# A change to a kernel

A Trainium2 kernel in raw Bass. Each change is traced through the code before it is run; then its result is given, and at the end why.

## The inputs

From the reference program:

~~~python
D_MODEL = 1024
BATCH = 1
SEQ = 2048
DEPTH = 1
SSM_HEADS = 16
SSM_HEAD_DIM = 64
SSM_INNER = SSM_HEADS * SSM_HEAD_DIM
SSM_GROUPS = 4
SSM_HEADS_PER_GROUP = SSM_HEADS // SSM_GROUPS
SSM_STATE = 128
SSM_CONV = 4
SSM_CHUNK = 128
SSM_CONV_DIM = SSM_INNER + 2 * SSM_GROUPS * SSM_STATE
ATTN_HEAD_DIM = 64
ATTN_SLOTS = 8
ATTN_PATTERNS = ((128, 1), (512, 4), (2048, 16))
ATTN_GROUPS = len(ATTN_PATTERNS)
ATTN_Q_WIDTH = ATTN_GROUPS * ATTN_SLOTS * ATTN_HEAD_DIM
ATTN_KV_WIDTH = ATTN_SLOTS * ATTN_HEAD_DIM
ATTN_BLOCK = 128
SC_WIDTH = 512
SC_CONV = 3
N_BRANCH = 3
NORM_EPS = 1e-6
SPLITS = (
    SSM_INNER,
    SSM_CONV_DIM,
    SSM_HEADS,
    ATTN_Q_WIDTH,
    ATTN_KV_WIDTH,
    ATTN_KV_WIDTH,
    ATTN_KV_WIDTH,
    SC_WIDTH,
    SC_WIDTH,
    SC_WIDTH,
    SC_WIDTH,
    N_BRANCH * D_MODEL,
)
IN_WIDTH = sum(SPLITS)
SPLIT_OFFSETS = tuple(int(o) for o in np.cumsum(SPLITS)[:-1])
kernel_name = "hybrid_ssd_dilated_attn_shortconv"
def setup_inputs(seed: int = 0) -> dict:
    key = jax.random.key(seed)
    ks = jax.random.split(key, 16)
    def nrm(k, shape, scale):
        return jax.random.normal(k, shape, jnp.float32) * scale
    x = nrm(ks[0], (BATCH, SEQ, D_MODEL), 1.0)
    norm_pre = 1.0 + nrm(ks[1], (DEPTH, D_MODEL), 0.05)
    norm_post = 1.0 + nrm(ks[2], (DEPTH, D_MODEL), 0.05)
    w_in = nrm(ks[3], (DEPTH, D_MODEL, IN_WIDTH), D_MODEL ** -0.5)
    ssm_conv_w = nrm(ks[4], (DEPTH, SSM_CONV, SSM_CONV_DIM), SSM_CONV ** -0.5)
    ssm_conv_b = nrm(ks[5], (DEPTH, SSM_CONV_DIM), 0.01)
    dt0 = jnp.exp(jax.random.uniform(ks[6], (DEPTH, SSM_HEADS), jnp.float32,
                                     math.log(1e-3), math.log(1e-1)))
    dt_bias = dt0 + jnp.log(-jnp.expm1(-dt0))
    a_log = jnp.log(jax.random.uniform(ks[7], (DEPTH, SSM_HEADS), jnp.float32, 1.0, 16.0))
    d_skip = 1.0 + nrm(ks[8], (DEPTH, SSM_HEADS), 0.05)
    ssm_norm = 1.0 + nrm(ks[9], (DEPTH, SSM_INNER), 0.05)
    sc_conv_w = nrm(ks[10], (DEPTH, SC_CONV, SC_WIDTH), SC_CONV ** -0.5)
    p_ssm = nrm(ks[11], (DEPTH, SSM_INNER, D_MODEL), SSM_INNER ** -0.5)
    p_attn = nrm(ks[12], (DEPTH, ATTN_KV_WIDTH, D_MODEL), ATTN_KV_WIDTH ** -0.5)
    p_sc = nrm(ks[13], (DEPTH, SC_WIDTH, D_MODEL), SC_WIDTH ** -0.5)
    w_out = nrm(ks[14], (DEPTH, D_MODEL, D_MODEL), D_MODEL ** -0.5)
    return {"x": x, "norm_pre": norm_pre, "norm_post": norm_post, "w_in": w_in,
            "ssm_conv_w": ssm_conv_w, "ssm_conv_b": ssm_conv_b, "dt_bias": dt_bias,
            "a_log": a_log, "d_skip": d_skip, "ssm_norm": ssm_norm, "sc_conv_w": sc_conv_w,
            "p_ssm": p_ssm, "p_attn": p_attn, "p_sc": p_sc, "w_out": w_out}
def setup_inputs(seed=0):
    import zlib
    import numpy as np
    out = dict(_drawn_inputs(seed))
    spreads = {}
    factors = {'ssm_conv_b': 6.037, 'd_skip': 9.164}
    for name, (base, spread) in spreads.items():
        noise = np.random.default_rng([zlib.crc32(name.encode()), seed]).standard_normal(out[name].shape)
        drawn = base * np.exp(spread * noise) if base else spread * noise
        out[name] = __import__('jax').numpy.asarray(drawn.astype(out[name].dtype))
    for name, factor in factors.items():
        out[name] = (out[name] * factor).astype(out[name].dtype)
    return out
~~~

## The kernel

This version passes the check below. Parts that the changes do not touch are left out, as marked.

~~~python
import itertools
from contextlib import ExitStack
import concourse.bass as bass
from concourse import mybir
F32 = mybir.dt.float32
F32R = mybir.dt.float32r
ALU = mybir.AluOpType
ACT = mybir.ActivationFunctionType
P = 128
SEQ, DM = 2048, 1024
KC = DM // P
TILES = SEQ // P
BANK = 512
SPANS = SEQ // BANK
HEADS, HDIM, GROUPS, STATE = 16, 64, 4, 128
SSM = HEADS * HDIM
HALF = SEQ // 2
GW = SSM // GROUPS
SLOTS, PATTERNS = 8, ((128, 1), (512, 4), (2048, 16))
KV = SLOTS * HDIM
PAIR = 2 * HDIM
OUT_W = HDIM + 1
# ... lines 23 to 43 left out
    def sem(self, name):
        return self.stack.enter_context(self.nc.semaphore(name))
# ... lines 46 to 53 left out
def matmul_by_columns(pe, out, lhs_t, rhs, start, stop):
    for at in (slice(0, P // 2), slice(P // 2, P)):
        last = pe.matmul(out[at], lhs_t[:, at], rhs, start=start, stop=stop, tile_position=(0, at.start))
    return last
def transpose_by_columns(pe, out, of, ident):
    for at in (slice(0, P // 2), slice(P // 2, P)):
        last = pe.transpose(out[at], of[:, at], ident, tile_position=(0, at.start))
# ... lines 61 to 78 left out
    first = {"z": C_Z, "xbc": C_XBC, "q": C_Q, "kv": C_Q + 3 * KV, "g": C_G, "gates": C_MERGE}[kind]
# ... lines 80 to 103 left out
def projection_stage(nc, w, d, kept, wt, v, v_all, ident, eps, spare, keep, last_stored):
    BPREP, TSTEP, DT, CHAIN = 1, 9, (41, 44), 46
    with ExitStack() as stack:
# ... lines 107 to 123 left out
        w_hi, w_lo = wt["w_hi"], wt["w_lo"]
# ... lines 125 to 154 left out
        stored = cleared_sems("p_stored", 4)
# ... lines 156 to 177 left out
        def wait_stage(eng, u, slot):
            n = stores_before(u, slot)
            if n:
                eng.wait_ge(stored[slot], 16 * n)
# ... lines 182 to 184 left out
        def sum_out(dve, u, m, n, a, b):
            kind, i, _ = SETS[u]
            to = out_block(u, m, n)
            if kind == "kv" and i < KV // PAIR // 2:
                ordered = lambda ap: ap.rearrange("p (b i r) -> p b i r", r=RUNS, i=P // RUNS)
                to, a, b = in_runs(to), ordered(a), ordered(b)
            return dve.tensor_tensor(to, a, b, ALU.add)
        with nc.Block() as block:
            @block.sync
            def _(sp):
# ... lines 195 to 199 left out
                def store_set(u):
                    kind, i, half = SETS[u]
                    tokens = slice(half * HALF, (half + 1) * HALF)
                    if kind == "q":
                        for part in range(2):
                            for m in range(2):
# ... lines 206 to 212 left out
                                for sl in range(2):
                                    to = d["qs"][tile, sl, part * HDIM:(part + 1) * HDIM].rearrange("p (r m) -> p r m", r=r)
                                    sp.dma_start(to[:, :, half * n:(half + 1) * n], stage[sl * HDIM:(sl + 1) * HDIM, slot
                                                                                          ].rearrange("p (r m) -> p r m", r=r)
                                                 ).then_inc(stored[slot], 16)
                    elif kind == "sc":
                        if i % 2:
                            sp.wait_ge(post_made, before(u, posted_by_dve) + 2)
                            sp.dma_start(d["y_sc"][i // 2, :, tokens], stage[:, u % 2 * 2]).then_inc(stored[u % 2 * 2], 16)
                    else:
                        for m in range(2):
# ... lines 224 to 228 left out
                            sp.dma_start(d[kind][2 * i + m, :, tokens], stage[:, slot]
                                         ).then_inc(stored[slot] if u < NSETS - 1 else last_stored, 16)
# ... lines 231 to 245 left out
                for u in range(NSETS):
# ... lines 247 to 259 left out
                    if BPREP <= u < BPREP + 8:
                        j = u - BPREP
                        for k in range(2):
                            to = d["h"][2 * (j // 4) + k].rearrange("p (c t) -> p c t", c=4)
# ... lines 264 to 283 left out
                    if u == 2:
# ... lines 285 to 293 left out
                        for to, of in ((bias_b, "dt_bias"), (alog_b, "a_log"), (v["dskip"], "d_skip")):
                            sp.dma_start(to[:], w[of][0:1, :].to_broadcast([P, HEADS])).then_inc(consts_loaded, 16)
# ... lines 296 to 309 left out
                    if u == NSETS - 2:
                        last = TURN + sum(n for _, n in SECOND_HALF[:4])
                        for slot in range(4):
                            sp.wait_ge(stored[slot], 16 * stores_before(last, slot))
# ... lines 314 to 324 left out
                for slot in range(4):
                    sp.wait_ge(stored[slot], 16 * stores_before(NSETS - 1, slot))
# ... lines 327 to 329 left out
            def _(pool):
# ... lines 331 to 336 left out
                def lo(u, k):
                    pool.wait_ge(hi_made, PRODUCTS * (u - 1) + k + 1)
                    tt(w_lo[:, k], weight(u, k), w_hi[:, k], ALU.subtract).then_inc(w_made, 1)
# ... lines 340 to 348 left out
                def first_set():
                    a11, a12, a21, a22 = (raw[m][:, 4 * k:4 * k + 4].rearrange("p c n -> p (c n)")
                                          for m in range(2) for k in range(2))
                    def split(k):
                        pool.tensor_copy(w_hi[:, k], weight(0, k)).then_inc(first_hi, 1)
                        pool.wait_ge(first_hi, k + 1)
                        tt(w_lo[:, k], weight(0, k), w_hi[:, k], ALU.subtract).then_inc(w_made, 1)
# ... lines 356 to 395 left out
            def _(pe):
# ... lines 397 to 411 left out
                def dt_product(half):
                    pe.wait_ge(dtw_made, 4)
                    for n, terms in enumerate((((0, 0), (4, 4)), ((8, 5), (0, 3)))):
                        for first, k in terms:
                            for c in range(4):
                                for part in range(2):
                                    for r in range(2):
                                        rows = slice(64 * r, 64 * r + 64)
# ... lines 420 to 479 left out
            def _(act):
# ... lines 481 to 521 left out
                def split_weight(u, k):
# ... lines 523 to 527 left out
                    act.activation(w_hi[:, k], weight(u, k), ACT.Copy).then_inc(hi_made, 1)
# ... lines 529 to 610 left out
            def _(dve):
# ... lines 612 to 711 left out
                for u in range(NSETS):
# ... lines 713 to 789 left out
                    if u - 1 in DT:
# ... lines 791 to 793 left out
                        rows = t0[:, half * TILES // 2 * HEADS:(half + 1) * TILES // 2 * HEADS].rearrange(
# ... lines 795 to 799 left out
                        tt(rows, both[:, 1], rows, ALU.add).then_inc(dt_made, 1)
# ... lines 801 to 846 left out
def load_keys(sp, d, k_raw, pair, sl, loaded):
    for half in range(2):
        sp.dma_start(k_raw[HDIM * half:HDIM * (half + 1)], d["kv"][pair, HDIM * sl:HDIM * (sl + 1)]).then_inc(loaded, 16)
def ssd_gates_stage(nc, w, d, h, wt, v, ident, eps, spare, keep, first):
    PAIRS, UNITS, ITEMS = TILES // 2, 3 * DM // P, 6
    raw = wt["raw"]
    w_hi, w_lo = (wt[n][:].rearrange("p k n -> p (k n)")[:, :3 * DM].rearrange("p (s c n) -> p s c n", s=3, c=KC)
                  for n in ("w_hi", "w_lo"))
    dt, cs, ecs, elast, wdec, tri, dskip = (v[n] for n in ("dt", "cs", "ecs", "elast", "wdec", "tri", "dskip"))
    with ExitStack() as stack:
# ... lines 857 to 859 left out
        x_tok, xdec, xd, sdec, state, yg, y, yn = (
# ... lines 861 to 873 left out
        ps_y = s.ps("s_psy", [P, 2, 2, GW])
# ... lines 875 to 884 left out
        stored, carried = first["y_out"], s.sem("s_carried")
        raw_loaded, w_hi_made, g_stored = s.sem("s_raw_loaded"), s.sem("s_whi_r"), first["g_stored"]
        y_made = s.sem("s_y_made")
# ... lines 888 to 903 left out
        with nc.Block() as block:
            @block.sync
            def _(sp):
# ... lines 907 to 923 left out
                def chunks(i, last):
                    for k in range(2):
                        c = 2 * i + k
                        if last and k:
                            sp.wait_ge(y_made, 4 * c + 8)
                            sp.dma_start(wt["work"][:, 0], d["kv"][SLOTS // 2]).then_inc(first["v"], 16)
                            sp.wait_ge(z_transposed, c + 1)
                            sp.dma_start(spare[:, :SEQ].bitcast(F32), d["qs"][0, 0]).then_inc(first["q0"], 16)
                        if not (last and k):
                            sp.wait_ge(y_made, 4 * c + 8)
# ... lines 934 to 941 left out
                        if last and k:
                            sp.wait_ge(y_made, 4 * c + 12)
# ... lines 944 to 948 left out
                        sp.dma_start(d["y_ssm"][:, :, bass.ds(c * P, P)].rearrange("b p t -> p b t"), y_out[:]
                                     ).then_inc(stored, 16)
# ... lines 951 to 953 left out
                with sp.Fori(0, PAIRS - 1) as i:
                    chunks(i, False)
                sp.wait_ge(first["kv_stored"], 32)
                chunks(PAIRS - 1, True)
            @block.gpsimd
            def _(pool):
                def split(u, slot):
                    pool.wait_ge(raw_loaded, 16 * u - 16)
                    wait_alone(pool, item_made, 2 * u, carried)
                    pool.tensor_copy(w_hi[:, slot], raw[:, 0]).then_inc(w_hi_made, 1)
                    pool.wait_ge(w_hi_made, u)
                    pool.tensor_tensor(w_lo[:, slot], raw[:, 0], w_hi[:, slot], ALU.subtract).then_inc(w_made, 1)
                def chunks(i, last):
                    for k in range(2):
# ... lines 968 to 973 left out
                        pool.tensor_tensor(heads(sdec[:]), heads(state[:]), spread(elast[:, at], HEADS), ALU.mult
# ... lines 975 to 988 left out
                pool.memset(state[:], 0.0).then_inc(state_made, 1)
                with pool.Fori(0, PAIRS - 1) as i:
                    chunks(i, False)
                chunks(PAIRS - 1, True)
            @block.tensor
            def _(pe):
                pe.sem_inc(y_made, 8)
                pe.sem_inc(update_made, 1)
                pe.sem_inc(item_made, 4)
                flat_y = ps_y[:].rearrange("p b a q -> p b (a q)")
                with pe.Fori(0, PAIRS) as i:
                    for k in range(2):
                        c = 2 * i + k
                        b_t, c_t = xbc_t[:, k, 8:12], xbc_t[:, k, 12:16]
                        def gates(half):
# ... lines 1004 to 1009 left out
                            for b in range(4 * part, 4 * part + 4):
                                hi, lo = (h[:, 2 * (j % 2) + b // 4, q, b % 4] for q in range(2))
                                pe.matmul(acc[:], w_hi[:, slot, b], hi, start=b == 0, stop=False)
                                pe.matmul(acc[:], w_hi[:, slot, b], lo, start=False, stop=False)
                                last = pe.matmul(acc[:], w_lo[:, slot, b], hi, start=False, stop=b == KC - 1)
                            if part == 1:
                                last.then_inc(item_made, 1)
                        def group(g):
                            pe.wait_ge(mix_made, 4 * c + g + 3)
                            pe.wait_ge(y_taken, 4 * c + g + 1)
# ... lines 1020 to 1027 stand in the diff
                            last = pe.transpose(ps_x[:, b * P:(b + 1) * P], xbc_t[:, k, b], ident[:])
                        last.then_inc(x_transposed, 1)
                        pe.wait_ge(out_taken, 2 * c + 1)
                        for g in range(GROUPS):
                            last = pe.transpose(ps_m[:, g * P:(g + 1) * P], b_t[:, g], ident[:])
                        last.then_inc(b_transposed, 1)
                        pe.wait_ge(out_taken, 2 * c + 2)
                        for g in range(GROUPS):
                            last = pe.matmul(ps_m[:, BANK + g * P:BANK + (g + 1) * P], b_t[:, g], c_t[:, g],
# ... lines 1037 to 1056 left out
                        for g in range(GROUPS):
                            last = pe.matmul(ps_m[:, g * GW:(g + 1) * GW], b_tok[:, g * P:(g + 1) * P],
                                             xdec[:, g * GW:(g + 1) * GW], start=True, stop=True)
# ... lines 1060 to 1069 left out
            def _(act):
# ... lines 1071 to 1073 left out
                act.sem_inc(stored, 16)
                act.sem_inc(item_taken, 1)
                act.sem_inc(loaded[0], 16)
                act.activation(w_hi[:, 1], raw[:, 0], ACT.Copy).then_inc(w_hi_made, 1)
# ... lines 1078 to 1093 left out
                def chunks(i, last_pair):
                    for k in range(2):
# ... lines 1096 to 1113 left out
                        for g in range(GROUPS):
                            at = slice(g * GW, (g + 1) * GW)
# ... lines 1116 to 1118 left out
                        act.activation(std[:], ss[:], ACT.Sqrt, bias=eps[:], scale=1.0 / GW).then_inc(std_made, 1)
# ... lines 1120 to 1122 left out
                        act.wait_ge(stored, 16 * c + 16)
# ... lines 1124 to 1129 left out
                with act.Fori(0, PAIRS - 1) as i:
                    chunks(i, False)
                chunks(PAIRS - 1, True)
            @block.vector
            def _(dve):
# ... lines 1135 to 1139 left out
                dve.tensor_tensor(w_lo[:, 1], raw[:, 0], w_hi[:, 1].bitcast(F32), ALU.subtract).then_inc(w_made, 1)
                dve.wait_ge(norm_loaded, 16)
                tt, stt = dve.tensor_tensor, dve.scalar_tensor_tensor
                with dve.Fori(0, PAIRS) as i:
                    for k in range(2):
# ... lines 1145 to 1149 left out
                        def combine(g):
                            dve.wait_ge(decay_made, 4 * c + g + 3)
                            dve.wait_ge(y_made, 4 * c + g + 7)
                            tt(mix[:, g % 2], fall[:, g % 2], cbm[:, g].unsqueeze(1).to_broadcast([P, 4, P]),
                               ALU.mult).then_inc(mix_made, 1)
                        def take(g):
                            at = slice(g * GW, (g + 1) * GW)
                            dve.wait_ge(y_made, 4 * c + g + 9)
# ... lines 1158 to 1160 left out
                            tt(y[:, at], ps_y[:, g % 2, 0], y[:, at], ALU.add).then_inc(y_taken, 1)
# ... lines 1162 to 1177 left out
                        tt(state[:], ps_m[:], sdec[:], ALU.add).then_inc(state_made, 1)
# ... lines 1179 to 1199 left out
FIRST_Y, FIRST_W, W_AHEAD, W_SPLIT = 4, 12, 5, 3
N_ATT, N_GT = 2 * 3 * (SLOTS // 2) * (PAIR + 4), KV // P * 2 * P
def first_y_hi(spare, c):
    return spare[:, c * HALF:(c + 1) * HALF]
def attention_stage(nc, w, d, ident, raw, y_lo, work, spare, first, split, att_all, handed, att_stored):
    NB, PAIRS = TILES, SLOTS // 2
# ... lines 1206 to 1208 left out
    NS, NV = len(steps), 12
    SPAN = NB // 2
    ALL = NS * PAIRS
    FIRST = NV // 3
    stores = [1, dil[1], 1]
    v_at = {at + n + NS * i: (i + (g == 0), g, n) for i in range(PAIRS) for g, at in ((1, 0), (2, SPAN), (0, 4 * SPAN + 4))
            for n in range(NV // 3) if i + (g == 0) < PAIRS}
# ... lines 1216 to 1218 left out
    turn_of = {x: n for n, x in enumerate(turns)}
    v_turns = [x for x in turns if x[0] == "v"]
    with ExitStack() as stack:
# ... lines 1222 to 1227 left out
        v_tok = s.sb("a_vt", [P, 3, NB, 2 * OUT_W])
# ... lines 1229 to 1232 left out
        probs_t = s.sb("a_probst", [P, 4, 4, P])
        y_at = {ALL - SPAN * 2 + 2 + 4 * (c % 2) + SPAN * (c // 2): c for c in range(FIRST_Y)}
        att_rest = att_all[:].rearrange("p (g b q) -> p g b q", g=2, b=NB)
        att = [s.sb("a_att", [P, NB, PAIR + 4])[:], att_rest[:, 0], att_rest[:, 1]]
        ps_s = s.ps("a_pss", [P, 2, 2, 2 * P])
        ps_t = s.ps("a_pst", [P, 4, 4, P])
        ps_o = s.ps("a_pso", [P, 2, 4, P])
# ... lines 1240 to 1252 left out
        stored = att_stored
# ... lines 1254 to 1267 left out
        def evacuate(eng, parity, copy, j):
# ... lines 1269 to 1271 left out
            g, sl, b = steps[j % NS]
            if width(g, b) == width(g, b + 1) == 2 * P:
                copy(probs_t[:, j % 4], ps_t[:, n % 4]).then_inc(t_taken[parity], 1)
            elif width(g, b + 1) == P:
                copy(probs_t[:, j % 4, 1::2], ps_t[:, n % 4, 1::2]).then_inc(t_taken[parity], 1)
            else:
                copy(probs_t[:, j % 4, 1:], ps_t[:, n % 4, 1:]).then_inc(t_taken[parity], 1)
        def evacuate_v(eng, parity, copy, which):
# ... lines 1280 to 1283 left out
            copy(v_tok[:, g, quarter * 4:quarter * 4 + 4].rearrange("p b (s q) -> p b s q", q=OUT_W)[:, :, :, :HDIM],
# ... lines 1285 to 1289 left out
        def split_hi(act, unit, sl):
            act.wait_ge(k_loaded, 32 * unit + 32)
            act.wait_ge(s_made, NS + NS // 2 * (unit - 1))
            act.activation(k_hi[:, sl], k_raw, ACT.Copy).then_inc(k_hi_made, 1)
# ... lines 1294 to 1301 left out
        def split_lo(pool, unit, sl):
            pool.wait_ge(k_hi_made, unit + FIRST)
            pool.tensor_tensor(k_lo[:, sl], k_raw, k_hi[:, sl].bitcast(F32), ALU.subtract).then_inc(k_made, 1)
# ... lines 1305 to 1312 left out
        with nc.Block() as block:
            @block.sync
            def _(sp):
                def load_k(pair, sl, unit):
                    sp.wait_ge(k_made, unit + FIRST)
                    load_keys(sp, d, k_raw, pair, sl, k_loaded)
                def load_q(pair, sl, unit, g):
                    sp.wait_ge(s_made, scored(unit, g))
                    sp.dma_start(q_s[g].bitcast(F32), d["qs"][4 * g + pair, sl]).then_inc(q_loaded[g], 16)
                def store(i, g):
                    sp.wait_ge(o_taken, 24 * i + 12 + 4 * g + 6)
                    to = d["att"][g, :, i:i + 1]
                    for r in range(stores[g]):
                        if g == 1:
                            n = NB // dil[1]
                            sp.dma_start(to.rearrange("(n p r) o q -> r p n (o q)", p=P, r=dil[1])[r],
                                         att[g][:, r * n:(r + 1) * n]
# ... lines 1330 to 1337 stand in the diff
                    sp.wait_ge(k_made, 2 * PAIRS + FIRST)
                    for c in range(4):
                        sp.dma_start(first_sc(work, c), d["y_sc"][c, :, :HALF]).then_inc(handed["sc_loaded"], 16)
                    sp.wait_ge(handed["w"], 1)
                    load_weights_of(sp, w, raw, 1, (0, 1), handed["raw_loaded"])
                load_q(0, 0, 0, 2)
                for i in range(PAIRS):
                    load_k(i, 1, 2 * i + 1)
                    load_q(i, 1, 2 * i + 1, 0)
                    if i + 1 < PAIRS:
# ... lines 1348 to 1351 left out
                    if i + 1 < PAIRS:
# ... lines 1353 to 1356 left out
                    for g in range(3):
                        if i + 1 < PAIRS:
# ... lines 1359 to 1362 left out
                sp.wait_ge(stored[0], 16 * stores[0] * (PAIRS + 1))
            @block.gpsimd
            def _(pool):
                pool.sem_inc(k_made, 1)
                pool.memset(v_tok[:].rearrange("p g b (s q) -> p (g b s) q", q=OUT_W)[:, :, HDIM:], 1.0
# ... lines 1368 to 1383 left out
                for i in range(PAIRS):
                    split_lo(pool, 2 * i + 1, 1)
                    if i + 1 < PAIRS:
                        order_values(pool, i + 1)
                        split_lo(pool, 2 * i + 2, 0)
                pool.wait_ge(handed["w_hi"], 1)
                pool.tensor_tensor(next_w_lo, raw[:, :FIRST_W], next_w_hi.bitcast(F32), ALU.subtract).then_inc(handed["w"], 1)
                for c in range(FIRST_Y):
                    pool.wait_ge(handed["y_hi"], c + 1)
                    pool.tensor_tensor(y_lo[c], y_lo[c].bitcast(F32), first_y_hi(spare, c).bitcast(F32), ALU.subtract
                                       ).then_inc(handed["y0"], 1)
            @block.tensor
            def _(pe):
# ... lines 1397 to 1413 left out
                def score(j):
                    g, sl, b = steps[j % NS]
                    unit = 2 * (j // NS) + sl
# ... lines 1417 to 1420 left out
                    if unit == 0 and g == 0:
                        pe.wait_ge(k_made, 2 + (b + 1) * FIRST // NB)
                    pe.wait_ge(masked, j + 1)
                    bank = ps_s[:, j % 2].rearrange("p e k -> p (e k)")
                    for e in range(2):
# ... lines 1426 to 1428 left out
                        for k, first in ((k_hi, True), (k_lo, False)):
                            keys = keys_of(k[:, sl], g, r, (m + 1) * P - n, n)
# ... lines 1431 to 1433 left out
                def turn(j):
                    g, sl, b = steps[j % NS]
# ... lines 1436 to 1443 left out
                def output(j):
                    g, sl, b = steps[j % NS]
                    n = turn_of["p", j]
                    if sl == 0 and b == 0:
                        for quarter in (2, 3):
                            v = turn_of["v", j // NS, g, quarter]
                            pe.wait_ge(t_taken[v % 2], v // 2 + 3)
                    pe.wait_ge(t_taken[n % 2], n // 2 + 3)
                    if j % 2 == 0:
                        pe.wait_ge(o_taken, j // 2 + 1)
# ... lines 1454 to 1462 stand in the diff
                for j in range(ALL + 4):
                    if j < ALL:
                        score(j)
                    if j in v_at:
# ... lines 1467 to 1473 stand in the diff
                act.sem_inc(exped, 4)
                act.sem_inc(t_taken[1], 2)
                copy = lambda to, of: act.activation(to, of, ACT.Copy)
                for n in range(FIRST):
                    split_first_hi(act, n)
                    if n % 2:
                        evacuate_v(act, 1, copy, (0, 0, n))
                for j in range(ALL + 2):
                    if j < ALL:
                        g, sl, b = steps[j % NS]
                        act.wait_ge(masked, j + 3)
                        act.wait_ge(p_turned, j + 1)
                        for e in range(2):
                            n = width(g, b + e)
                            last = act.activation(probs[:, j % 4, e, 2 * P - n:], scores[:, j % 4, e, 2 * P - n:],
                                                  ACT.Exp, bias=att[g][:, b + e, 2 * OUT_W + sl:2 * OUT_W + sl + 1],
# ... lines 1490 to 1492 left out
                        if j % (NS // 2) == SPAN + 2 and unit < 2 * PAIRS:
                            split_hi(act, unit, unit % 2)
                    if j == ALL - 20:
                        act.wait_ge(next_loaded, 160)
                        act.wait_ge(s_made, NS + NS // 2 * (2 * PAIRS - 1))
                        copy(next_w_hi, raw[:, :FIRST_W]).then_inc(handed["w_hi"], 1)
                    if j in y_at:
                        c = y_at[j]
                        act.wait_ge(s_made, scored(2 * PAIRS, c * HALF // SEQ))
                        copy(first_y_hi(spare, c), y_lo[c].bitcast(F32)).then_inc(handed["y_hi"], 1)
# ... lines 1503 to 1507 left out
            def _(dve):
# ... lines 1509 to 1511 left out
                for g in range(3):
                    dve.sem_inc(stored[g], 16 * stores[g])
# ... lines 1514 to 1519 left out
                for j in range(ALL + 5):
                    if j < ALL:
                        g, sl, b = steps[j % NS]
                        if j % SPAN == 0:
                            dve.wait_ge(stored[g], 16 * stores[g] * (j // NS + 1))
                        dve.wait_ge(exped, j + 1)
                        dve.wait_ge(s_made, j + 1 + NS)
                        for e in range(2):
                            n = width(g, b + e)
                            last = dve.tensor_tensor_reduce(
                                out=scores[:, j % 4, e, 2 * P - n:], in0=ps_s[:, j % 2, e, 2 * P - n:],
                                in1=bands[g][:, 2 * P - n:], scale=-HDIM ** -0.5, scalar=-NEG, op0=ALU.add, op1=ALU.min,
                                accum_out=att[g][:, b + e, 2 * OUT_W + sl:2 * OUT_W + sl + 1])
# ... lines 1533 to 1537 left out
                    if j >= 6 and j % 2 == 0:
                        grp = j // 2 - 3
                        g, sl, b = steps[2 * grp % NS]
                        dve.wait_ge(o_made, 2 * grp + 6)
                        dve.tensor_copy(att[g][:, b:b + 4, sl * OUT_W:(sl + 1) * OUT_W], ps_o[:, grp % 2, :, :OUT_W]
# ... lines 1543 to 1545 left out
def merge_branches_stage(nc, w, d, ident, raw, y_lo_of_ssd, work, spare, split_keys, att_all, total_odd, acc,
                         handed, att_stored, stored, out_ahead, parts):
    NM, UNITS, LATE, FULL, SECOND, SSM_N = DM // P, 20, 4, 8, 12, 8
    with ExitStack() as stack:
        s = Scope(nc, stack)
        y_hi_of_rest, y_lo_of_rest = s.sb("b_yhi", [P, 12, HALF], F32R), s.sb("b_ylo", [P, 8, HALF], F32R)
        y_hi = [first_y_hi(spare, c) for c in range(FIRST_Y)] + [y_hi_of_rest[:, c] for c in range(12)]
        w_hi, w_lo = (x[:].rearrange("p k (c n) -> p k c n", n=P) for x in split_keys)
        att = att_all[:, :N_ATT].rearrange("p (t g a q) -> p t g a q", t=2, g=3, q=PAIR + 4)
# ... lines 1555 to 1558 left out
        top = s.sb("b_top", [P, 2, SLOTS])
        low = s.sb("b_low", [P, 2, 3, SLOTS])
        ex = s.sb("b_ex", [P, 2, 3, SLOTS])
        den = s.sb("b_den", [P, 2, SLOTS])
# ... lines 1563 to 1572 left out
        partial_loaded, raw_loaded = s.sems("b_partial_loaded", 2), handed["raw_loaded"]
        w_hi_made, w_made, y_hi_made, y0_made = (handed[n] for n in ("w_hi", "w", "y_hi", "y0"))
# ... lines 1575 to 1584 left out
        def halves(t, g):
            return att[:, t, g, :, :2 * OUT_W].rearrange("p a (s q) -> p a s q", q=OUT_W)[:, :, :, :HDIM]
        def whole(t):
            return att[:, t, 1, :, :PAIR].rearrange("p a (s q) -> p a s q", q=HDIM)
        def share(t, g):
            return ex[:, t, g].rearrange("p (a s) -> p a s", s=2).unsqueeze(3).to_broadcast([P, SLOTS // 2, 2, HDIM])
# ... lines 1591 to 1601 left out
        with nc.Block() as block:
            @block.sync
            def _(sp):
                def load_weights(first, u, branches=None):
                    m = u - (0 if first == 0 else LATE if first < SECOND else SECOND)
                    for br, (_, p, at, n) in enumerate(BRANCHES):
                        if branches is not None and br not in branches:
                            continue
                        if chunks_of(first).start <= at < chunks_of(first).stop:
                            sp.wait_ge(w_made, LATE if first == LATE else LATE + 2 + br if branches is not None else u)
                            to = raw_of(u if first == LATE else 0, slice(at, at + n))
                            sp.dma_start(to, w[p][0, :, bass.ds(m * P, P)].rearrange("(c p) n -> p c n", p=P)
# ... lines 1614 to 1624 left out
                def load_att(pair):
# ... lines 1626 to 1628 left out
                    for g in (0, 2, 1):
                        if g == 1:
                            sp.wait_ge(turned, pair + 1)
                        sp.dma_start(att[:, :, g].rearrange("p t a q -> p t (a q)"),
                                     d["att"][g, pair * 2 * P:(pair + 1) * 2 * P].rearrange("(t p) a q -> p t (a q)", p=P)
                                     ).then_inc(att_loaded, 16)
                def load_late(u):
                    k = u % 2
                    sp.wait_ge(summed, max(u, LATE + 1))
# ... lines 1638 to 1646 stand in the diff
                    pair = u if u < LATE else u - LATE
                    m = u if u < LATE else u - LATE
                    if u == LATE:
                        load_late(u)
                    if LATE <= u < FULL - 1:
                        load_late(u + 1)
                    for lane, br in lanes(u, k) if merging else ():
                        if u == 0:
# ... lines 1655 to 1688 left out
                    sp.dma_start(total_of(m, 0), total[k]).then_inc(stored[k], 16)
                def second_half(i, last):
                    for k in range(2):
# ... lines 1692 to 1703 left out
                        sp.dma_start(total_of(2 * i + k, 1), total[k]).then_inc(stored[k], 16)
                with sp.Fori(0, NM // 2 - 1) as i:
                    second_half(i, False)
                for k in range(2):
                    sp.wait_ge(stored[k], 16 * (SECOND // 2) + 16)
# ... lines 1709 to 1716 left out
            def _(pool):
# ... lines 1718 to 1720 left out
                def split(u, k, at):
                    if at.start == 0:
                        first = slice(0, SSM_N)
                        pool.wait_ge(w_first_hi, whole_unit(u) + 1 if isinstance(u, int) else u - 3)
                        tt(w_lo[:, k, first], raw[:, first], w_hi[:, k, first].bitcast(F32), ALU.subtract
# ... lines 1726 to 1728 left out
                    tt(w_lo[:, k, at], raw_of(u if at.start == 12 else 0, at), w_hi[:, k, at].bitcast(F32), ALU.subtract
# ... lines 1730 to 1753 left out
            def _(act):
                for k in range(2):
                    act.sem_inc(stored[k], 16)
                act.sem_inc(y_stored, 16)
                act.sem_inc(w_first_hi, 1)
                copy = lambda to, of: act.activation(to, of, ACT.Copy)
                def hi_of_y(chunks):
                    for c in chunks:
                        act.wait_ge(y_loaded[c // 2], 32)
                        copy(y_hi[c], y_raw[c]).then_inc(y_hi_made, 1)
                def split(u, k, at, raw_at):
# ... lines 1765 to 1775 left out
                    if at.start == 0:
                        first = slice(0, SSM_N)
                        copy(w_hi[:, k, first], raw[:, first]).then_inc(w_first_hi, 1)
                        act.wait_ge(raw_loaded[1], raw_at[1])
                        at = slice(SSM_N, at.stop)
                    copy(w_hi[:, k, at], raw_of(u if at.start == 12 else 0, at)).then_inc(w_hi_made, 1)
# ... lines 1782 to 1797 left out
                for c in range(FIRST_Y, SSM_N):
                    copy(y_hi[c], y_raw[c]).then_inc(y_hi_made, 1)
                for u in range(SECOND):
                    split(u + 1, (u + 1) % 2, chunks_of(u + 1), [raw_count(u + 1, part) for part in range(2)])
                    if u == 0:
                        act.wait_ge(handed["sc_loaded"], 64)
                        for c in sc_raw:
                            copy(y_hi[c], sc_raw[c]).then_inc(y_hi_made, 1)
# ... lines 1806 to 1830 left out
                for c in range(W_SPLIT):
                    act.wait_ge(out_ahead[1 + c], 16)
                    copy(ow_hi[c], ow_raw[c]).then_inc(parts["w_hi"], 1)
            @block.tensor
            def _(pe):
                pe.sem_inc(turned, 1)
                def products(u, k, first):
                    if first != LATE:
                        pe.wait_ge(w_first_made, u + 1 if first < LATE else u - 3)
                    for lane, br in lanes(first, k):
# ... lines 1841 to 1845 left out
                        for c, t in sorted(steps, key=lambda x: x[1]) if first == LATE else steps:
# ... lines 1847 to 1851 left out
                            to = acc[:, lane, span]
# ... lines 1853 to 1870 left out
            def _(dve):
# ... lines 1872 to 1876 left out
                def weigh(pair):
# ... lines 1878 to 1900 left out
                    tt(ex[:], ex[:], den[:].unsqueeze(2).to_broadcast([P, 2, 3, SLOTS]), ALU.mult).then_inc(ex_scaled, 1)
# ... lines 1902 to 1924 left out
                def add_first(n, k, use):
                    dve.wait_ge(stored[k], 16 * use + 16)
# ... lines 1927 to 1973 left out
                def lo_of_w(c):
                    dve.wait_ge(parts["w_hi"], c + 1)
# ... lines 1976 to 1989 left out
def use_of(lane, u, first=None):
    first = first if first is not None else u if isinstance(u, int) else 12
    return u if first < 4 else 4 + (u - 4) // 2 if first < 8 else u - 8 if lane == 2 else u - 2
def output_buffers(raw, work, spare, split, att_all):
    w_hi = [split[c // 4][:].rearrange("p k (c n) -> p (k c) n", n=DM)[:, c % 4] for c in range(KC)]
# ... lines 1995 to 2000 left out
def output_stage(nc, w, d, out, eps, raw, y_lo, work, spare, split, att_all, total_odd, b_acc, total_stored, out_ahead,
                 parts):
    with ExitStack() as stack:
        s = Scope(nc, stack)
        w_hi, w_raw, m_raw, m_hi, m_lo = output_buffers(raw, work, spare, split, att_all)
# ... lines 2006 to 2019 left out
        y_made = s.sem("o_y_made")
        y_free = s.sem("o_y_free")
        stored = s.sems("o_stored", 2)
        with nc.Block() as block:
            @block.sync
            def _(sp):
# ... lines 2026 to 2029 left out
                def load_x(c, k):
                    sp.wait_ge(y_made, c + 1)
# ... lines 2032 to 2048 left out
            def _(act):
# ... lines 2050 to 2059 left out
                for c in range(W_SPLIT, KC):
                    act.wait_ge(w_loaded[c], 16)
                    act.activation(w_hi[c], w_raw[c], ACT.Copy).then_inc(w_hi_made, 1)
# ... lines 2063 to 2070 left out
            def _(pool):
                pool.sem_inc(y_free, 2)
                with pool.Fori(0, TILES // 2) as i:
                    for k in range(2):
                        c = 2 * i + k
                        pool.wait_ge(y_made, c + 3)
                        pool.dma_start(out[0, bass.ds(c * P, P), :], y[:, k]).then_inc(stored[k], 16)
                        pool.wait_ge(stored[k], 16 * i + 16)
                        pool.sem_inc(y_free, 1)
            @block.tensor
            def _(pe):
                pe.sem_inc(acc_made, 2)
                def product(c, k):
                    pe.wait_ge(m_made, c + 3)
                    pe.wait_ge(acc_taken, c + 1)
                    for b in range(KC):
                        pe.wait_ge(w_made, b + 1)
                        for t in range(2):
                            span = slice(t * BANK, (t + 1) * BANK)
                            to = acc[:, k, span]
                            pe.matmul(to, m_hi[:, k, b], w_hi[b][:, span], start=b == 0, stop=False)
                            pe.matmul(to, m_hi[:, k, b], w_lo[b][:, span], start=False, stop=False)
                            last = pe.matmul(to, m_lo[:, k, b], w_hi[b][:, span], start=False, stop=b == KC - 1)
# ... lines 2094 to 2098 left out
            def _(dve):
                dve.sem_inc(m_made, 2)
                dve.sem_inc(acc_taken, 2)
                dve.sem_inc(y_made, 2)
# ... lines 2103 to 2105 left out
                def finish(c, k, use):
# ... lines 2107 to 2114 left out
                    dve.tensor_tensor(y[:, k], y[:, k], x_sb[:, k], ALU.add).then_inc(y_made, 1)
# ... lines 2116 to 2118 left out
                for c in range(W_SPLIT, KC):
                    dve.wait_ge(w_hi_made, c + 1)
                    dve.tensor_tensor(w_lo[c], w_raw[c], w_hi[c].bitcast(F32), ALU.subtract).then_inc(w_made, 1)
# ... lines 2122 to 2129 left out
def build(nc, w, out):
    def scratch(name, shape):
        return nc.dram_tensor(name, shape, F32, kind="Internal").ap()
    d = {"h": scratch("s_h", [4, P, 4 * BANK]), "t": scratch("s_t", [4, P, 4 * BANK]), "z": scratch("s_z", [SSM // P, P, SEQ]),
# ... lines 2134 to 2138 left out
         "att": scratch("s_att", [3, SEQ, SLOTS // 2, PAIR + 4]),
         "y_attn": scratch("s_yattn", [4, P, SEQ]), "merged": scratch("s_merged", [8, P, SEQ])}
    with ExitStack() as stack:
# ... lines 2142 to 2147 left out
        first = {n: s.sem("first_" + n + "_loaded") for n in ("v", "k", "q0", "q1")}
        first["y_out"], first["g_stored"], first["kv_stored"] = (
            s.sem("scan_y_stored"), s.sems("scan_g_stored", 2), s.sem("last_kv_stored"))
        with ExitStack() as inner:
            k = Scope(nc, inner)
            kept = k.sb("h_kept", [P, 4, 2, 4, BANK], F32R)
            wt = {"raw": k.sb("raw", [P, 2, KC, P]), "w_hi": k.sb("w_hi", [P, PRODUCTS, BANK], F32R),
                  "w_lo": k.sb("w_lo", [P, PRODUCTS, BANK], F32R), "work": work}
            v_all = k.sb("v_all", [P, 6 * TILES * HEADS])
            v = {n: v_all[:, j * TILES * HEADS:(j + 1) * TILES * HEADS]
                 for j, n in enumerate(("dt", "a", "cs", "ecs", "elast", "wdec"))}
            v.update({"tri": k.sb("v_tri", [P, P]), "ones": k.sb("v_ones", [P, P]), "dskip": dskip})
            projection_stage(nc, w, d, kept, wt, v, v_all, ident, eps, spare, keep[:], first["kv_stored"])
            ssd_gates_stage(nc, w, d, kept, wt, v, ident, eps, spare, keep[:], first)
        with ExitStack() as inner:
            k = Scope(nc, inner)
            raw = k.sb("b_raw", [P, 16, P])
            y_lo = k.sb("b_ylo_ssd", [P, 8, HALF], F32R)
# ... lines 2166 to 2172 stand in the diff
            out_ahead = [k.sem("m_ahead_loaded")] + k.sems("w_ahead_loaded", W_AHEAD)
            attention_stage(nc, w, d, ident, raw, y_lo, work, spare, first, split, att_all, handed, att_stored)
            acc = k.ps("b_acc", [P, 3, HALF])
            parts = {n: k.sem("first_parts_" + n) for n in ("m_hi", "m", "w_hi", "w")}
            merge_branches_stage(nc, w, d, ident, raw, y_lo, work, spare, split, att_all, total_odd, acc, handed,
                                 att_stored, stored, out_ahead, parts)
            output_stage(nc, w, d, out, eps, raw, y_lo, work, spare, split, att_all, total_odd, acc, stored, out_ahead,
                         parts)
INS = ("x", "norm_pre", "norm_post", "w_in", "ssm_conv_w", "ssm_conv_b", "dt_bias", "a_log", "d_skip", "ssm_norm",
# ... lines 2182 to 2192 left out
~~~

## The check

Each version is built for the chip and then run in the instruction-level simulator with its race detector on. The run must end, and the outputs must be finite and agree with the reference within bounds. A version can fail by a data race, a semaphore race, a deadlock, NaN or inf, wrong values, a read of memory that it has not written, or a refusal by the build. The simulator fills memory that was never written with NaN and refuses most reads of bytes that still belong to an earlier tile.

## Change 1, to the kernel above

~~~diff
--- before.py
+++ after.py
@@ -1020,8 +1020,8 @@
                             for j in range(4):
                                 matmul_by_columns(pe, ps_y[:, g % 2, 0, j * HDIM:(j + 1) * HDIM], mix[:, g % 2, j],
                                                   xdt[:, g * GW + j * HDIM:g * GW + (j + 1) * HDIM], start=True, stop=True)
-                            pe.matmul(ps_y[:, g % 2, 1], c_t[:, g], state[:, g * GW:(g + 1) * GW], start=True,
-                                      stop=True).then_inc(y_made, 1)
+                            matmul_by_columns(pe, ps_y[:, g % 2, 1], c_t[:, g], state[:, g * GW:(g + 1) * GW], start=True,
+                                              stop=True).then_inc(y_made, 1)
                         pe.wait_ge(loaded[k], 16 * i + 16)
                         pe.wait_ge(gated, c + 1)
                         for b in range(KC):
@@ -1330,8 +1330,13 @@
                                          ).then_inc(stored[g], 16)
                         else:
                             order = "(n p) o q -> p n (o q)" if g == 0 else "(p n) o q -> p n (o q)"
-                            sp.dma_start(to.rearrange(order, p=P), att[g]
-                                         ).then_inc(stored[g], 16)
+                            to = to.rearrange(order, p=P)
+                            if i == PAIRS - 1 and g == 2:
+                                rows = 2 * P // NB
+                                sp.dma_start(to[:rows], att[g][:rows]).then_inc(handed["first_rows"], 16)
+                                sp.dma_start(to[rows:], att[g][rows:]).then_inc(stored[g], 16)
+                            else:
+                                sp.dma_start(to, att[g]).then_inc(stored[g], 16)
                 def load_ahead():
                     sp.wait_ge(v_turned, NV * PAIRS)
                     sp.wait_ge(v_ordered, FIRST * PAIRS)
@@ -1454,9 +1459,9 @@
                     for e in range(2):
                         first = 2 - width(g, b + e) // P
                         for h in range(first, 2):
-                            last = pe.matmul(ps_o[:, j // 2 % 2, (b + e) % 4, :OUT_W], probs_t[:, j % 4, 2 * e + h],
-                                             v_tok[:, g, b + e - 1 + h, sl * OUT_W:(sl + 1) * OUT_W],
-                                             start=h == first, stop=h == 1)
+                            last = matmul_by_columns(pe, ps_o[:, j // 2 % 2, (b + e) % 4, :OUT_W], probs_t[:, j % 4, 2 * e + h],
+                                                     v_tok[:, g, b + e - 1 + h, sl * OUT_W:(sl + 1) * OUT_W],
+                                                     start=h == first, stop=h == 1)
                     last.then_inc(o_made, 1)
                 for n in range(FIRST):
                     turn_values((0, 0, n))
@@ -1467,7 +1472,8 @@
                         turn_values(v_at[j])
                     if 2 <= j < ALL + 2:
                         turn(j - 2)
-                    if j >= 4:
+                    if j >= 4 and j % 2:
+                        output(j - 5)
                         output(j - 4)
             @block.scalar
             def _(act):
@@ -1638,9 +1644,12 @@
                     load_gate(k, 2, u - LATE, 0)
                     sp.wait_ge(stored[k], 16 * (u // 2) + 16)
                     sp.dma_start(total[k], total_of(u - LATE, 0)).then_inc(partial_loaded[k], 16)
-                for g, stores in enumerate((1, PATTERNS[1][1], 1)):
+                for g, stores in enumerate((1, PATTERNS[1][1])):
                     sp.wait_ge(att_stored[g], 16 * stores * (SLOTS // 2 + 1))
+                sp.wait_ge(att_stored[2], 16 * (SLOTS // 2))
+                sp.wait_ge(handed["first_rows"], 16)
                 load_att(0)
+                sp.wait_ge(att_stored[2], 16 * (SLOTS // 2 + 1))
                 for u in range(SECOND):
                     k = u % 2
                     merging = u < LATE or u >= FULL
@@ -2166,7 +2175,7 @@
             y_lo = [y_lo[:, c] for c in range(8)]
             split = [k.sb("key_hi", [P, 2, SEQ], F32R), k.sb("key_lo", [P, 2, SEQ], F32R)]
             att_all = k.sb("att_all", [P, 2 * TILES * (PAIR + 4)])
-            handed = {n: k.sem("handed_" + n) for n in ("w_hi", "w", "y_hi", "y0", "sc_loaded")}
+            handed = {n: k.sem("handed_" + n) for n in ("w_hi", "w", "y_hi", "y0", "sc_loaded", "first_rows")}
             handed["raw_loaded"] = k.sems("handed_raw_loaded", 2)
             att_stored, stored = k.sems("att_stored", 3), k.sems("total_stored", 2)
             total_odd = keep
~~~

### Trace

1. The hunks, in order.
 - `group(g)`: the state product into `ps_y[:, g % 2, 1]` becomes two column halves through `matmul_by_columns`; `y_made` rises on the last.
 - `store`: for `i == PAIRS - 1 and g == 2` the store splits at `rows = 2 * P // NB`. The first part increments `handed["first_rows"]`, the second `stored[2]`.
 - `output(j)`: the products into `ps_o` become column halves.
 - The PE loop: outputs run in pairs on odd `j`.
 - Merge, SP: before `load_att(0)` the wait on `att_stored[2]` drops from `16 * (SLOTS // 2 + 1)` to `16 * (SLOTS // 2)`, plus `first_rows`. The full wait moves behind `load_att(0)`.
 - `build`: one more semaphore, `first_rows`.

2. `group(g)`. `ps_y` is `[P, 2, 2, GW]` with GW = 256, so `ps_y[:, g % 2]` is 512 fp32, one bank. The helper writes partitions 0-63 from `c_t[:, g][:, 0:64]` and 64-127 from the other columns. Does the second start flag disturb the first half? The Trainium skill's PSUM page says the clear covers the bank in the written quadrants only, and clears bits, not data. Each product is a complete group, so nothing is lost. The helper has `return last`, so `.then_inc(y_made, 1)` is valid and still adds one per group. The skill's tensor page says matmuls complete in program order, so the last increment covers both halves. The tile positions (0,0) and (0,64) match the output partitions. The operand declarations are left out.

3. `output(j)`. `ps_o` is `[P, 2, 4, P]`: each `j // 2 % 2` is one bank. For h = first, half 0 starts, then half 1 starts in quadrants 2-3. For h = 1 both accumulate. Quadrants 0-1 are cleared only by half 0's own start, so the second term adds onto the first. `probs_t` and `v_tok` take the default dtype of `s.sb`, whereas the F32R buffers name it. The output stays 65 columns wide. `o_made` still rises once per `output`.

4. The paired outputs. The left-out `steps` has NS entries. The DVE copy takes four blocks per two steps, giving 3 patterns × 2 sides × 8 = 48, and ALL = 192. The loop is `range(ALL + 4)`, j = 0..195. First trips: j = 5 runs output(0), output(1), and j = 7 runs 2, 3. A middle trip j = 101 runs 96, 97. The last j = 195 runs 190, 191. All 192 run once, in order.
 Is a `probs_t` slot overwritten before its old reader? `evacuate` for step j follows `turn(j)`, issued at trip j + 2. For odd j + 2 the previous odd trip is j, which issued output(j-4). For even j + 2, trip j + 1 issued up to output(j-3). So output(j-4) precedes turn(j) either way, and four slots suffice.

5. Can the delay deadlock? Only even outputs move, one trip later. DVE at even j waits `o_made` for output(j-5), which is odd-numbered and still issued at PE trip j - 1. Output(j) with even j waits `o_taken` ≥ j // 2 + 1, namely the copy of group j/2 - 2, done by DVE at its trip j + 2, before PE trip j + 5 needs it. PE trip L - 1 needs mask(L-3) and exp(L-3), both earlier than the evacuation of step L - 2. No cycle appears in the printed lines. The waits inside `evacuate` are left out.
 For `v_tok`, pattern 0 of the next pair is turned from trip 36. Outputs through 31 are issued at trip 35, an odd trip, as in the old order.

6. The split store. rows = 256 // 16 = 16. The order `"(p n) o q -> p n (o q)"` gives token = 16p + n, so the first 16 partitions hold tokens 0..255. `load_att(0)` reads `d["att"][g, 0:256]`, so the DRAM bytes it needs from this store are exactly the first part. The remainder writes tokens 256..2047, disjoint in DRAM.

7. Counts. `stored[2]` gets 16 from the DVE, 16 for each of i = 0, 1, 2, and 16 from the remainder: 80 in all, matching the later wait of 16 × 5. Could the wait for 64 be met by the remainder's increments in place of store 2's? DVE waits `stored[g]` ≥ `16 * stores[g] * (j // NS + 1)` = 64 before writing pair 3 of pattern 2, and the last store waits `o_taken` beyond that. Store 2 has therefore landed before the remainder is issued, and 64 is already reached.

8. The SBUF side of the same store. At the new wait the remainder, `sp.dma_start(to[rows:], att[g][rows:])`, may still be in flight. Does `load_att(0)` write what it reads? `att_rest = att_all[:].rearrange("p (g b q) -> ...", g=2, b=NB)` and `att[2]` is `att_rest[:, 1]`. One pattern is 16 × 132 = 2112 fp32, so `att[2]` is elements 2112..4223 of `att_all`, and the remainder reads those on partitions 16..127.
 In the merge stage, `att = att_all[:, :N_ATT].rearrange("p (t g a q) -> ...", t=2, g=3)` with N_ATT = 2·3·4·132 = 3168. Each (t, g) block is 528 elements. The block t = 1, g = 2 starts at (3 + 2)·528 = 2640 and ends at 3167. The block t = 1, g = 1 is 2112..2639. Both lie inside `att[2]`, and the load writes them on all 128 partitions.
 The g = 2 load overlaps the remainder's source in elements 2640..3167 of partitions 16..127. The g = 1 load follows only `turned` ≥ 1, which `pe.sem_inc(turned, 1)` meets, and overlaps 2112..2639.

9. Does anything else order them? The waits before `load_att(0)` are the full counts of patterns 0 and 1, 64 on `att_stored[2]`, and `first_rows`. By step 7, 64 is reached without the remainder. `first_rows` belongs to another DMA. The attention stage's printed final wait is on `stored[0]`. Both DMAs are issued by SP, but the Trainium skill's DMA page says only the completion semaphore orders two DMAs and nothing orders them across the 16 engines. The only wait that covers the remainder, `16 * (SLOTS // 2 + 1)`, now stands after the load. The first lines of `load_att` are left out, but the relocated full wait is the printed line that serves this purpose.

10. `first_rows` is created in `handed`, used once, waited at 16, and enters at 0 like its neighbours. It closes.

11. Weighing: steps 2 to 7 and 10 close. Step 8 is an unordered write over SBUF bytes that an outstanding store reads, present on every schedule as a missing order. The DRAM reasoning behind the split holds, but the aliasing of `att_all` defeats it. A race report on `att_all`, between the remainder store of pattern 2 and `load_att(0)`, is the expected first failure.

Verdict before the run: it fails with a data race (chance of passing: 5 in 100).

### Result

The version failed with a data race.

~~~text
RaceCondition: Single-core race (core 0)
WRITE(att_all) without proper synchronization with prior op READ(att_all) that updates att_stored2 to 80, but this WRITE only waited on att_stored2 >= 64 since its last clear or decrement (4 increments before that are not counted). Both are SDMA packets (numbered per (queue, engine) ring, over the whole run, in the order their producers registered them): prior is packets on HWDGE queue of SP (qSPDynamicHW) engines 0,1,2,3,4,5,6,7,8,9,10,11,12,13,14,15 (#635 on engine 0); current is packets on HWDGE queue of SP (qSPDynamicHW) engines 0,1,2,3,4,5,6,7,8,9,10,11,12,13,14,15 (#637 on engine 0): the [cut]
Prior Instruction I-16409 :  SP DMACopy out=[dt.float32@s_att_set+2298252:[[528, 1792], [1, 1], [1, 132]]] in=[dt.float32@att_all_set+69696:[[4224, 112], [132, 16], [1, 132]]] queue=qSPDynamicHW mode=Copy oob_is_err=True cce_op=AluOpType.bypass single_packet=False ant_dge_precooked=False  update:S[att_stored2]+=16
Current Instruction I-22788 :  SP DMACopy out=[dt.float32@att_all_set+1056:[[4224, 128], [1584, 2], [1, 528]]] in=[dt.float32@s_att_set+2162688:[[528, 128], [67584, 2], [1, 528]]] queue=qSPDynamicHW mode=Copy oob_is_err=True cce_op=AluOpType.bypass single_packet=False ant_dge_precooked=True  update:S[b_att_loaded]+=16
~~~

## Trying a fix

Step 8 found it: the prior read, `att_all` offset 69696, is partition 16, element 2112; the write at 1056 with step 1584 is pattern 2's load, whose second block starts at 2640. The load needs `att_stored2` at 80, not 64; pattern 0's load touches none of these bytes.

~~~diff
--- before.py
+++ after.py
@@ -1634,4 +1634,6 @@
                         sp.wait_ge(o1_made, pair)
                     for g in (0, 2, 1):
+                        if pair == 0 and g == 2:
+                            sp.wait_ge(att_stored[2], 16 * (SLOTS // 2 + 1))
                         if g == 1:
                             sp.wait_ge(turned, pair + 1)
@@ -1650,5 +1652,4 @@
                 sp.wait_ge(handed["first_rows"], 16)
                 load_att(0)
-                sp.wait_ge(att_stored[2], 16 * (SLOTS // 2 + 1))
                 for u in range(SECOND):
                     k = u % 2
~~~

The wait for 80 now stands before both overlapping loads, patterns 2 and 1. Pattern 0's load still precedes it and writes elements 0..527 and 1584..2111, all in `att[1]`, whose stores are fully awaited. The 80 comes from stores already issued, so no deadlock is added. The remaining risk is a later fault in left-out merge lines or in the column-split products, which the race stopped from showing. Chance of passing: 88 in 100.

The patched version passed the check.

The run confirms that a wait for 80 before the pattern 2 and pattern 1 loads cures the race in the simulator; the patched version was not run on a chip. It gives up their overlap with the remainder; only pattern 0's load keeps it. That load needs neither the wait for 64 nor `first_rows`, which could move into the branch. "The 80 comes from stores already issued" is wrong: 16 comes from `dve.sem_inc`, 64 from stores.

## Why change 1 failed

The deciding rule is on the Trainium skill's DMA page: a later DMA's write follows an earlier DMA's read only within one queue of one engine; across the engines, waiting for the earlier DMA's full completion count is what orders them. Before the change, pattern 2's last store was one whole DMA and SP waited for its full count before `load_att(0)`, so that wait covered the DRAM rows and the SBUF source together. The split proved the DRAM rows ready, not the source free. A chip is exposed too, since nothing orders DMAs across the 16 engines: the store could write freshly loaded bytes into `d["att"]` as the last pair's values. How often that would happen is not run.

The trace in hindsight. The verdict was right. Step 8 decided it, with step 9 showing that no other printed wait covers the remainder. The message names only the g = 2 load; the g = 1 overlap that step 8 also names is not in it, and the patched version's wait covers that load as well, because g = 1 comes after g = 2. Step 3 rested on the left-out `s.sb` default dtype, step 4 on the left-out `steps`, step 5 on the left-out waits inside `evacuate`, and step 9 on a guess about the first lines of `load_att`; the race shows that no sufficient wait stood there. Step 9 is also too wide in saying that only the completion semaphore orders two DMAs: within one ring a later write does follow an earlier read, but here the remainder's 112 partitions and the load's 128 are spread differently over the 16 engines, so shared bytes ride different rings and its conclusion holds. The patched version keeps the column halves, the paired outputs and the split store, which settles those doubts for the simulator only.

To carry over. When a store is split so that a later load may start after its first part, check the store's on-chip source as well as its DRAM destination: compute whether the load's target aliases the bytes that the unfinished part still reads, and which completion count covers them.
